# A change to a kernel

A Trainium2 kernel in raw Bass. Each change is traced through the code before it is run; then its result is given, and at the end why.

## The inputs

From the reference program:

~~~python
D_MODEL = 2048
BATCH = 1
SEQ = 256
DEPTH = 2
N_A_LAYERS = DEPTH // 2
N_B_LAYERS = DEPTH - N_A_LAYERS
SSM_WIDTH = D_MODEL // 2
SSM_GROUP = 16
SSM_GROUPS = SSM_WIDTH // SSM_GROUP
SSM_STATE = 64
DT_MIN = 0.001
DT_MAX = 0.1
N_HEADS = 16
HEAD_DIM = 128
N_KV_HEADS = 4
HEADS_PER_KV = N_HEADS // N_KV_HEADS
ATTN_WIDTH = N_HEADS * HEAD_DIM
KV_WIDTH = N_KV_HEADS * HEAD_DIM
N_BRANCH = 3
CMP_BLOCK = 32
CMP_STRIDE = 16
SEL_BLOCK = 64
N_SELECT = 16
WINDOW = 512
Q_BLOCK = 64
B_IN_WIDTH = ATTN_WIDTH * (1 + N_BRANCH) + N_BRANCH * N_HEADS
LN_EPS = 1e-5
DEEPNORM_ALPHA = (2 * DEPTH) ** 0.25
DEEPNORM_BETA = (8 * DEPTH) ** -0.25
MASK_VALUE = -1e30
FORCE_SCORE = 1e6
DEPTH_2 = 1
EPS = 1e-6
CHUNK = 64
A_HEADS = 8
A_DK = 128
A_DV = 128
A_WIDTH = A_HEADS * A_DV
B_QK_HEADS = 4
B_V_HEADS = 8
B_DK = 128
B_DV = 128
B_WIDTH = B_V_HEADS * B_DV
CONV = 4
B_CONV_CH = 2 * B_QK_HEADS * B_DK + B_WIDTH
MIX_WIDTH = A_WIDTH + B_WIDTH
P_HEADS = 8
N_KEYS = 128
P_DKEY = 256
def setup_inputs(seed=0):
    out = dict(first_inputs(seed))
    for name, value in second_inputs(seed + 1).items():
        if name != "x":
            out[name + "_2"] = value
    return out
def setup_inputs(seed=0):
    import zlib
    import numpy as np
    out = dict(_drawn_inputs(seed))
    spreads = {}
    factors = {'a_lam_re': 64.0,
     'a_lam_im': 29.016,
     'a_log_dt': 31.488,
     'a_b_re': 34.808,
     'a_b_im': 36.864,
     'a_c_re': 34.184,
     'a_c_im': 34.304,
     'a_b_glu': 61.037,
     'cmp_pos_k': 64.0,
     'cmp_pos_v': 8.0,
     'hgrn_norm_g_2': 57.886,
     'gdn_norm_g_2': 58.392,
     'final_norm_g_2': 24.596,
     'ffn_norm_g_2': 19.873}
    for name, (base, spread) in spreads.items():
        noise = np.random.default_rng([zlib.crc32(name.encode()), seed]).standard_normal(out[name].shape)
        drawn = base * np.exp(spread * noise) if base else spread * noise
        out[name] = jnp.asarray(drawn.astype(out[name].dtype))
    for name, factor in factors.items():
        out[name] = (out[name] * factor).astype(out[name].dtype)
    return out
~~~

## The kernel

This version passes the check below. Parts that the changes do not touch are left out, as marked.

~~~python
import itertools
from collections import namedtuple
from contextlib import ExitStack
import numpy as np
import concourse.bass as bass
from concourse import mybir
F32 = mybir.dt.float32
F32R = mybir.dt.float32r
BF16 = mybir.dt.bfloat16
U32 = mybir.dt.uint32
ALU = mybir.AluOpType
ACT = mybir.ActivationFunctionType
AX = mybir.AxisListType
P = 128
T = 256
# ... lines 16 to 22 left out
BANKS = 3
BANK = 512
# ... lines 25 to 29 left out
NCMP, CSTRIDE, CBLOCK = (T - 32) // 16 + 1, 16, 32
# ... lines 31 to 33 left out
ALPHA = 4.0 ** 0.25
# ... lines 35 to 46 left out
AT_B_OUT = AT_B_IN + N_B_IN
# ... lines 48 to 82 left out
Stage = namedtuple("Stage", "sync tensor scalar vector gpsimd last_rows last_squares", defaults=(None,) * 3)
# ... lines 84 to 86 left out
    before = c - SLOTS
# ... lines 88 to 93 left out
    def __call__(self, ins, sem=None):
        sem = self.own if sem is None else sem
# ... lines 96 to 99 left out
class Kernel:
    def __init__(self, nc, ctx, ins, out):
        self.nc, self.ctx, self.ins, self.out, self.part = nc, ctx, ins, out, []
# ... lines 103 to 109 left out
        self.bank_free = self.sem("bank_free")
        self.cleared = self.sem("semaphores_cleared")
        (self.rows_done, self.rows_drained, self.first_in, self.normed, self.turned, self.flattened, self.x_high,
         self.x_low, self.x_packed) = (self.sem("next_" + n) for n in
                                       "rows_done rows_drained first_pieces normed turned flattened x_high x_low "
                                       "x_packed".split())
        self.kept = []
        self.issued = 0
        self.vstep, self.astep, self.gstep = self.sem("vector_step"), self.sem("scalar_step"), self.sem("pool_step")
# ... lines 119 to 122 left out
        self.part = []
    def sem(self, name):
        handle = self.nc.alloc_semaphore(name)
        self.part.append(handle)
        return handle
    def owned(self):
        own, self.part = self.part, []
# ... lines 130 to 139 left out
    def at(self, off, n):
        assert WORK0 + off + n <= MEM, (off, n)
        return self.mem[:, WORK0 + off:WORK0 + off + n]
    def split_x(self, low, at=0, n=KC * T):
        return self.rounded[:, X_HIGH + at:X_HIGH + at + n], self.at(low, n // 2).bitcast(BF16)
    def split_small(self, low, n, at=0):
# ... lines 146 to 151 left out
    def stepper(self, eng, own):
        key = id(own)
        if key not in self.steps:
            self.steps[key] = Steps(eng, own)
        self.steps[key].eng = eng
        return self.steps[key]
    def stream(self, sp, upto, ahead=RAW):
        upto = min(PIECES * upto + ahead, PIECES * AT_EXPERTS + RAW)
        while self.issued < upto:
# ... lines 161 to 164 left out
            src = self.ins[name]
            groups = (end - i) // RAW
            if i >= RAW and groups >= 2 and not PIECES * AT_GLU <= i < PIECES * AT_A_OUT:
                with sp.Fori(0, groups) as g:
                    for j in range(RAW):
                        sp.wait_ge(self.low_done, g * RAW + (i + j - RAW + 1))
                        sp.dma_start(self.raw(ring(i + j) % RAW),
                                     src[bass.ds(g * RAW + (i + j + shift), 1)].rearrange("a p n -> (a p) n")
                                     ).then_inc(self.landed[ring(i + j) % RAW], 16)
                self.issued += groups * RAW
            else:
                if i >= RAW:
                    sp.wait_ge(self.low_done, i - RAW + 1)
                sp.dma_start(self.raw(ring(i) % RAW), src[source(i) + shift]).then_inc(self.landed[ring(i) % RAW], 16)
# ... lines 179 to 217 left out
        t, part = divmod(c, PIECES)
# ... lines 219 to 242 left out
    def split_and_drain(self, eng, first, n, split, emit=None):
        def pieces(c, g):
            for part in range(PIECES):
                split(eng, PIECES * (first + c) + part, g, PIECES * BANKS)
# ... lines 247 to 283 left out
class FirstTile:
# ... lines 285 to 291 left out
        for part in range(PIECES):
# ... lines 293 to 295 left out
    def turn(self, pe, src, tt, h):
        k = self.k
        pe.wait_ge(k.normed, 4 * self.index + 2 * tt + h + 1)
        for q in (2 * h, 2 * h + 1):
            if tt:
                pe.wait_ge(k.flattened, 8 * self.index + q + 1)
            for i in range(4):
                at = tt * D + (4 * q + i) * P
                mm = k.nc.tensor.transpose(k.ps[:, self.banks[q], i * P:(i + 1) * P], src[:, at:at + P], k.ident)
            mm.then_inc(k.turned, 1)
# ... lines 306 to 320 left out
    def flatten(self, act, tt, q):
        k = self.k
        act.wait_ge(k.turned, 8 * self.index + 4 * tt + q + 1)
# ... lines 324 to 343 left out
class Residual:
# ... lines 345 to 351 left out
        at = PIECES * (self.first + j)
        return range(at + (0 if j else RAW), at + PIECES)
    def drained(self, j):
        return self.first + j + 1 + BANKS
    def fetch(self, sp, upto):
        for i, (to, name, layer) in enumerate(self.loads):
            self.k.stream(sp, self.first + 2 + 2 * i, ahead=0)
            src = self.k.ins[name]
            sp.dma_start(to, src if layer is None else src[layer]).then_inc(self.rows_in, 16)
# ... lines 361 to 368 left out
        for part in range(2):
# ... lines 370 to 400 left out
    def last_rows(self, dve, v, tt):
        k, n = self.k, self.n
        t = self.first + n - 1
        at = tt * D + (n - 2) * 256
# ... lines 405 to 416 left out
        at = tt * D + (n - 1) * 256
# ... lines 418 to 427 left out
        else:
            out.then_inc(k.bank_free, 1)
            dve.wait_ge(k.bank_free, self.drained(n - 1))
# ... lines 431 to 434 left out
        at = tt * D + j * 256
        a(self.k.nc.scalar.activation(self.stats[:, 64:320], self.dst[:, at:at + 256], ACT.Square,
                                      accum_out=self.stats[:, self.n * tt + j:self.n * tt + j + 1]), self.squared)
    def last_squares(self, act, a, tt):
# ... lines 439 to 443 left out
        else:
            act.wait_ge(k.bank_free, self.drained(self.n - 1))
# ... lines 446 to 454 left out
    def high(self, act):
        k, n = self.k, self.n
        a = k.stepper(act, k.astep)
        def squares(j):
            act.wait_ge(k.bank_free, self.drained(j))
# ... lines 460 to 467 left out
    def low(self, dve):
        k, n = self.k, self.n
        v = k.stepper(dve, k.vstep)
        def rows(a, j):
            return a.rearrange("p (a n) -> p a n", a=TT)[:, :, j * 256:(j + 1) * 256]
        for j in range(n):
            for c in self.pieces(j):
                k.low(dve, c)
            if 0 < j < n - 1:
# ... lines 477 to 482 left out
                if self.scale != 1.0:
                    dve.wait_ge(k.bank_free, self.drained(j - 1))
# ... lines 485 to 490 left out
STEP = 4
# ... lines 492 to 500 left out
def s5_mixer(k):
# ... lines 502 to 505 left out
    names = "lr li ldt dt lrdt x r half mag sh am1 inv t0 t1 m2 m4 dec p0 p1 p2 p3 zero".split()
# ... lines 507 to 513 left out
    for block, of in ((cs1, "c s ns"), (power[0], "cr ci nci"), (power[1], "ar ai nai")):
        for i, name in enumerate(of.split()):
# ... lines 516 to 534 left out
    xs, z_done, g_high, g_low, sig_done, y_done, y_high, y_low = (k.sem(n) for n in (
        "x_rows z_silu g_high g_low sigmoids y_gated y_high y_low").split())
# ... lines 537 to 541 left out
    loaded, consts, bc_in, skip_in = (k.sem(n) for n in "s5_params consts_landed s5_matrices s5_channels".split())
    dt_ready, angle, trig, negated, cleared, b_in_dense, c_in_dense, dense_ready, expanded, based, coefs = (
        k.sem(n) for n in ("dt_ready angle_ready trig_ready c_negated cleared b_dense c_dense dense_ready expanded "
                           "bases coefficients").split())
# ... lines 546 to 551 left out
    powers, turned, b_copied, c_powers = (k.sem(n) for n in "b_powers b_turned b_copied c_powers".split())
    gel = k.at(S5_GEL, 2048)
    NEAR = STEP - 1
# ... lines 555 to 558 left out
    s_sum, s_read, m_sum, decay, decay_wide, m_copied, m_ready, h_ready, y_sum, gelu_done = (k.sem("s5_" + n) for n in (
        "group_sums sums_read kernels_sum decay decay_wide kernels_copied kernels_ready states_ready y_sum gelu").split())
    S_BANK, Y_BANK = (4, 0), (4, 6)
# ... lines 562 to 577 left out
    def scalar(act):
        a = k.stepper(act, k.astep)
# ... lines 580 to 598 left out
        def make_dense(out, src, sem):
            for part in range(2):
                for f in range(2):
                    ins = nc.scalar.copy(dense_of(out, part, f), own(src, part, f))
            ins.then_inc(sem, 1)
        def expand(n):
# ... lines 605 to 607 left out
            if n in (2, 3):
                act.wait_ge(turned, 4 * n)
# ... lines 610 to 616 left out
        def turned_out(l):
            for n in range(4):
                act.wait_ge(turned, 4 * l + n + 1)
# ... lines 620 to 626 left out
        def drain(t):
            act.wait_ge(k.multiplied, PIECES * (t + 1))
            dst, src = uz[:, t * BANK:(t + 1) * BANK], ps[:, t % BANKS, :]
            if t < N_A_IN // 2:
                dst = dst.rearrange("p (b l n) -> p b l n", b=2, l=STEP)
                src = src.rearrange("p (b n l) -> p b l n", b=2, l=STEP)
            nc.scalar.copy(dst, src).then_inc(k.bank_free, 1)
# ... lines 634 to 652 left out
        for h in range(2):
            for s in range(4):
                rows = slice(32 * s, 32 * s + 32)
                dst = mats[h].rearrange("p (n c) -> p n c", c=P)[rows, :, 32 * s:32 * s + 32]
                src = ps[rows, 2 + h, 0:4 * NEAR * 32].rearrange("p (n c) -> p n c", c=32)
                nc.scalar.copy(dst, src).then_inc(m_copied, 1)
# ... lines 659 to 672 left out
        for h in range(2):
            act.wait_ge(y_sum, 2 * h + 2)
            for n in range(2):
                j = 4 * h + 2 * n
                dst = gel[:, j * T:(j + 2) * T].rearrange("p (b n l) -> p b l n", b=2, l=STEP)
                src = ps[:, Y_BANK[h] + n, :].rearrange("p (b l n) -> p b l n", b=2, l=STEP)
                nc.scalar.activation(dst, src, ACT.Gelu_apprx_tanh).then_inc(gelu_done, 1)
# ... lines 680 to 700 left out
    def tensor(pe):
        def turn(l):
            src = (bb, b2)[min(l, 1)]
# ... lines 704 to 706 left out
            for n in range(4):
                if l:
                    pe.wait_ge(b_copied, 4 * (l - 1) + n + 1)
                for j in range(4):
                    at = n * BANK + j * P
                    mm = nc.tensor.transpose(ps[:, 4 + n, j * P:(j + 1) * P], src[:, at:at + P], k.ident)
                mm.then_inc(turned, 1)
# ... lines 714 to 833 left out
    def gpsimd(pool):
        g = k.stepper(pool, k.gstep)
        tt = nc.gpsimd.tensor_tensor
        for a in (bb, ct[1], ct[2], ct[3], mats[1]):
            nc.gpsimd.memset(a, 0.0).then_inc(cleared, 1)
        g(nc.gpsimd.memset(q["zero"], 0.0))
        wide = lambda a, n: a.unsqueeze(1).to_broadcast([P, n, 32])
        blocks = lambda a: a.rearrange("p (n i) -> p n i", i=32)
        of = lambda a, i: a[:, 32 * i:32 * i + 32]
        def double(src, dst):
            g(tt(blocks(p96), blocks(src), wide(of(src, 0), 3), ALU.mult))
            g(tt(q["p3"], of(src, 1), of(src, 1), ALU.mult))
            g(tt(of(dst, 0), of(p96, 0), q["p3"], ALU.subtract))
            return tt(dst[:, 32:96], p96[:, 32:96], p96[:, 32:96], ALU.add)
        pool.wait_ge(based, 1)
        g(tt(q["ns"], q["zero"], q["s"], ALU.subtract))
        g(double(cs1, cs2))
        g(tt(q["m2"], q["mag"], q["mag"], ALU.mult))
        pool.wait_ge(based, 2)
        g(tt(q["nci"], q["zero"], q["ci"], ALU.subtract), coefs)
        g(tt(q["nai"], q["zero"], q["ai"], ALU.subtract), coefs)
        g(tt(blocks(power[2]), blocks(cs2), wide(q["m2"], 3), ALU.mult), coefs)
        g(tt(blocks(p96), blocks(power[2]), wide(q["ar"], 3), ALU.mult))
        g(tt(blocks(power[3][:, 32:96]), blocks(power[1][:, 32:96]), wide(of(power[2], 0), 2), ALU.mult))
        g(tt(of(power[3], 0), of(power[2], 2), q["ai"], ALU.mult))
        g(tt(power[3], power[3], p96, ALU.add), coefs)
        g(double(cs2, cs4))
        g(tt(q["m4"], q["m2"], q["m2"], ALU.mult))
        order = lambda a: a.rearrange("p (h j s) -> p h s j", j=4, s=4)
        flat = lambda a: a.rearrange("p (h s j) -> p h s j", s=4, j=4)
        g(nc.gpsimd.tensor_copy(flat(q["dec"]), order(q["m4"])), decay)
        g(nc.gpsimd.tensor_copy(flat(level[0]), order(cs4)), coefs)
        for n in range(5):
            g(double(level[n], level[n + 1]), coefs)
    def vector(dve):
        v = k.stepper(dve, k.vstep)
# ... lines 870 to 889 left out
        for part in TWO_PI[1:]:
# ... lines 891 to 918 left out
        def turn_by(n, src, block, conjugate=False):
# ... lines 920 to 922 left out
            v(tt(out, f4(src), block[:, 0:32].unsqueeze(1).unsqueeze(3).to_broadcast([P, 2, 32, 16]), ALU.mult))
            low(1)
            v(tt(f4(tmp), f4(src), (by[:, ::-1] if conjugate else by).unsqueeze(3).to_broadcast([P, 2, 32, 16]),
# ... lines 926 to 1028 left out
    def last_rows(dve, v, tt_):
# ... lines 1030 to 1045 left out
    return Stage(sync=sync, scalar=scalar, tensor=tensor, gpsimd=gpsimd, vector=vector, last_rows=last_rows)
# ... lines 1047 to 1049 left out
ATT_SRC, GATE_LOW, ATT_OUT, OUTS = ATT + 1024, ATT + 4992, ATT + 3776, 7
# ... lines 1051 to 1065 left out
def attention(k, before):
# ... lines 1067 to 1079 left out
    src = [k.at(ATT_SRC + CBLOCK * n_cmp * i, CBLOCK * n_cmp) for i in range(2)]
# ... lines 1081 to 1091 left out
    w_in, g_sum, g_done = (k.sem("gate_" + n) for n in "weights sum done".split())
    k_in, v_in, small_in, src_ready, hid_sum, hid_out, out_sum, c_out = (k.sem("cmp_" + n) for n in (
        "k_weights v_weights small_weights raised hidden_sum hidden_gelu sum copied").split())
    (masks, c_scores, c_raised, c_exp, c_norm, s_ready, m_ready, e_ready, turned, c_turned, pt_ready, ct_ready, o_ready,
     o_read, z_ready, y_ready, full, split) = (k.sem("att_" + n) for n in (
         "masks cmp_scores cmp_raised cmp_exp cmp_norm scores_ready max_ready probs_ready turned cmp_turned "
         "turned_copied cmp_copied out_ready out_read z_ready y_ready y_turned y_high").split())
    pre, h1, moments = k.at(12288, 4096), k.at(H1, 4096), k.at(LN_ST + 48, 16)
    var, root = (k.sem("ln1_" + n) for n in "var root".split())
    def drained(s):
        return AT_KV + s + 1 + BANKS
# ... lines 1103 to 1110 left out
        at = (tile + g // 2) * BANK + kb * 256 + (g % 2) * HD
        return kv[:, at:at + HD]
    low = k.sem("att_y_low")
    tail = Residual(k, 2, AT_B_OUT, N_B_OUT, yT, k.at(H1, 4096), ALPHA, k.at(Z + 4096, 4096), k.at(LN2_ST, 96),
# ... lines 1115 to 1117 left out
    def sync(sp):
# ... lines 1119 to 1127 left out
        tail.fetch(sp, AT_IN2)
    def tensor(pe):
        at = [PIECES]
# ... lines 1131 to 1150 left out
        def turn(i):
# ... lines 1152 to 1164 left out
            mm.then_inc(turned, 1)
# ... lines 1166 to 1188 left out
        for part in range(PIECES - 1):
# ... lines 1190 to 1195 left out
        for part in range(PIECES):
            tile.products(pe, 1, part)
        small_product(k, tile.flat, w_gate, 48, 64, ps[:, 3, :], 1).then_inc(g_sum, 1)
        for n, p in enumerate(AT_HID):
# ... lines 1200 to 1204 left out
            for l in range(16 * part, 16 * part + 16):
                mm = nc.tensor.matmul(ps[:, 4 + i, 0:n_cmp], w1[i][:, l * P:(l + 1) * P],
                                      src[i][:, l * n_cmp:(l + 1) * n_cmp], start=(l == 0), stop=(l == CBLOCK - 1))
# ... lines 1208 to 1219 left out
        for j in range(HEADS // 2):
            upto(AT_CSCORES + PIECES * j)
            pe.wait_ge(c_out, 2)
            pe.wait_ge(k.bank_free, drained(N_KV + j))
# ... lines 1224 to 1248 left out
        tail.part(pe, 0, low, 2)
# ... lines 1250 to 1252 left out
        tail.part(pe, 1, low, 4)
# ... lines 1254 to 1256 left out
        tail.part(pe, 2, low, 6)
        tail.part(pe, 3, low, 8)
        tail.multiply(pe)
    def scalar(act):
        a = k.stepper(act, k.astep)
        at = [PIECES]
# ... lines 1263 to 1276 left out
        def exps(i):
# ... lines 1278 to 1280 left out
            if i >= 2:
                act.wait_ge(turned, i - 1)
# ... lines 1283 to 1287 left out
        def copy(i):
            tt, h = STEPS[i]
            act.wait_ge(turned, i + 1)
# ... lines 1291 to 1304 left out
        def silu(m, b0, b1):
            act.wait_ge(k.bank_free, drained(N_KV + 8 + 3 * m + b1 - 1))
# ... lines 1307 to 1318 left out
        for part in range(PIECES):
# ... lines 1320 to 1339 left out
        for p in range(AT_STEP[0], n_pieces + 1):
# ... lines 1341 to 1352 left out
            if p in AT_Z:
                silu(AT_Z.index(p), 0, 3)
            if p == n_pieces - 2:
                drain(N_ATT - 2)
                silu(HEADS // 2 - 1, 0, 2)
        def y_high(j):
            act.wait_ge(full, j + 1)
            act.wait_ge(k.multiplied, first + n_pieces - 3 + j // 2)
            nc.scalar.copy(mh[:, j * BANK:(j + 1) * BANK], ps[:, Y_BANKS[j], :]).then_inc(split, 1)
        tail.first_high(act)
# ... lines 1363 to 1365 left out
        silu(HEADS // 2 - 1, 2, 3)
        for j in range(3, 8):
            y_high(j)
        tail.high(act)
    def vector(dve):
        v = k.stepper(dve, k.vstep)
        tt_ = nc.vector.tensor_tensor
        at = [PIECES]
# ... lines 1374 to 1377 left out
        def raise_source(i):
            dve.wait_ge(small_in, 64)
            dve.wait_ge(k.bank_free, drained(2 * i + 1))
            tiles = kv[:, 2 * i * BANK:(2 * i + 2) * BANK].rearrange("p (h t) -> p h t", t=T)
            places = src[i].rearrange("p (l h b) -> p l h b", l=CBLOCK, h=KVH)
# ... lines 1383 to 1437 left out
        for tt in range(TT):
            before.last_rows(dve, v, tt)
# ... lines 1440 to 1445 left out
        for part in range(PIECES):
# ... lines 1447 to 1482 left out
        def y_low(j):
            dve.wait_ge(split, j + 1)
            tt_(ml[:, j * BANK:(j + 1) * BANK], ps[:, Y_BANKS[j], :], mh[:, j * BANK:(j + 1) * BANK].bitcast(F32),
                ALU.subtract).then_inc(low, 1)
        tail.first_low(dve)
# ... lines 1488 to 1494 left out
        tail.low(dve)
    return Stage(sync=sync, tensor=tensor, scalar=scalar, vector=vector, last_rows=tail.last_rows)
BDK = 128
MIX_LOW, H3 = 32768, 34816
FFN_G, FFN_ST, FIN_SQ = 4096, 6144, 6656
H2, MIX = 0, 4096
AF, AQ, AI = 8192, 10240, 12288
PRB, QKV, TOK = 14336, 18432, 22528
CM, UM, TM, QM = 14336, 6144, 18432, 20480
NM, AM, QKT = 26624, 28672, 30720
MASKS, GDN_SMALL, BA, W_BETA, BETA_LOW = 32768, 34176, 34752, 34784, 35040
# ... lines 1506 to 1517 left out
def second_mixers(k, before):
# ... lines 1519 to 1524 left out
    ln_var, ln_root, h2_ready, rows_summed, msq_ready, rms_root = (k.sem("ln2_" + n) for n in (
        "var root rows sums means rms_root").split())
    tile = FirstTile(k, 1, xT, k.at(FLAT2, 4096), k.at(FIRST2, 4096), (4, 5, 6, 7), PACKED2)
    first, n_pieces = PIECES * AT_IN2, PIECES * N_IN2
    w, ba = k.at(W_BETA, KC * 16), k.at(BA, 32)
    src, qkv, tok, cw = k.at(PRB, 4096), k.at(QKV, 4096), k.at(TOK, 4096), k.at(GDN_SMALL, 64)
# ... lines 1531 to 1534 left out
    small = {name: sm[:, 16 + 16 * i:32 + 16 * i] for i, name in enumerate(
        "beta x relu low ex g gc ekd egc bg ss rs root na".split())}
# ... lines 1537 to 1541 left out
    m3 = lambda a: a.rearrange("p (n s) -> p n s", s=P)
    h3 = lambda a: a.rearrange("p (h d) -> p h d", h=BVH)
    half = lambda a, f: a[:, f * 1024:(f + 1) * 1024]
    wide = lambda b: ps[:, b:b + 2, :].rearrange("p b n -> p (b n)")
    tok4 = tok.rearrange("p (t c d) -> p t c d", t=TT, d=P)
    qk4 = tok4[:, :, 0:8, :]
    v_of = lambda tt: tok[:, tt * D + 1024:(tt + 1) * D]
    spread = lambda name, tt: small[name][:, tt * 8:tt * 8 + 8].unsqueeze(2).to_broadcast([P, BVH, P])
    aq, af = k.at(AQ, 2048), k.at(AF, 2048)
    qa, ka, hb, ktok, en = (k.at(o, 2048) for o in (QA, KA, HB, KTOK, EN))
    reset = k.at(RESET, 1024)
    st = [k.at(HG_ST + 1024 * i, 1024) for i in range(2)]
    att = [k.at(HG_ATT + 1024 * i, 1024) for i in range(2)]
    fac, lg, tri = k.at(HG_FAC, 64), k.at(HG_LG, 64), k.at(HG_TRI, CH)
    lb, oml = lg[:, 48:56], lg[:, 56:64]
    chunks = lambda a: a.rearrange("p (n c) -> p n c", c=CH)
    gains, nst, sq = k.at(GAINS, 256), k.at(NORM_ST, 160), k.at(SQ, 1024)
    z = [k.at(ZA, 2048), k.at(ZB, 2048)]
# ... lines 1560 to 1567 stand in the diff
         "gc_rows rows_read diffs exps small_exp values_scaled").split())
    (kk_sum, n_ready, c_ready, q_sum, q_copied, du_sum, t_done, u_done, first_turned, u_turned, qk_sum, qk_read) = (k.sem("gs_" + n) for n in (
        "kk_sum n_ready c_ready q_sum q_copied du_sum t_done u_done c0_turned u_turned qk_sum qk_read").split())
    (vn_sum, vn_ready, kd_ready, o_sum, s_sum, s_ready, ks_sum, r_ready, qs_sum, qs_read, o0_out, o1_out) = (
        k.sem("go_" + n) for n in (
            "values_sum values kd_ready out_sum state_sum state ks_sum r_ready qs_sum qs_read out0_copied out1").split())
    (lb_exp, sig, f_ready, logged, centred, exps, scaled, kturned, kt_ready, att_ready, att_masked, ds_ready,
     ho_ready, hs_ready, fac_in, ho_copied) = (k.sem("hg_" + n) for n in (
         "lb_ready sigmoids f_ready log_f centred exps scaled turned k_tokens att_ready att_masked ds_ready "
         "out_ready state_ready fac_in out_copied").split())
    head_squared = k.sem("gg_head_squares")
    squared, mean, root, gated, full, split = (k.sem("gn_" + n) for n in
                                               "squares means roots gated mix_turned mix_high".split())
    def drained(s):
        return AT_IN2 + s + 1 + BANKS
    def kind(n):
        return "channel" if n < 16 * PIECES else "token"
    low = k.sem("mix_low")
    tail = Residual(k, 3, AT_OUT2, N_OUT2, mixT, k.at(H2, 4096), 1.0, k.at(H3, 4096), k.at(FFN_ST, 320),
                    ((k.at(FFN_G, 2048), "ffn_norm_g_2", None),))
    MIX_TURN, MIX_BANKS = (0, 1, 2, 4, 5, 3, 6, 7), (4, 5, 6, 7, 3, 4, 5, 6)
    def sync(sp):
        tile.fetch(sp)
        sp.dma_start(w, k.ins["w_beta"]).then_inc(w_in, 16)
        sp.dma_start(cw, k.ins["conv_w"]).then_inc(conv_in, 16)
# ... lines 1593 to 1599 left out
        tail.fetch(sp, AT_WQ)
    def tensor(pe):
        at = [PIECES]
# ... lines 1603 to 1611 left out
        def turn(n):
            b, tt = divmod(n, 2)
            bank = 4 + n if n < 4 else 3
            pe.wait_ge(silu, 4 * b + 4)
            if n < 4:
                pe.wait_ge(gr_read, 1)
            else:
                pe.wait_ge(copied, n)
            for j in range(4):
                c = 4 * b + j
                mm = nc.tensor.transpose(ps[:, bank, j * P:(j + 1) * P], qkv[:, c * T + tt * P:c * T + tt * P + P],
                                         k.ident)
            mm.then_inc(turned, 1)
# ... lines 1625 to 1639 left out
        for part in range(PIECES):
# ... lines 1641 to 1645 left out
        for part in range(PIECES):
            tile.products(pe, 1, part)
        small_product(k, tile.flat, w, 16, 16, ps[:, 3, :], 1).then_inc(b_sum, 1)
# ... lines 1649 to 1663 left out
        pe.wait_ge(copied, 4)
# ... lines 1665 to 1761 left out
        pe.wait_ge(k.bank_free, drained(19))
# ... lines 1763 to 1806 left out
        tail.part(pe, 0, low, 2)
        for i in range(5, 8):
            turn_mix(i)
        tail.part(pe, 1, low, 6)
        tail.part(pe, 2, low, 6)
        tail.part(pe, 3, low, 8)
        tail.multiply(pe)
    def scalar(act):
        a = k.stepper(act, k.astep)
        at = [PIECES]
        def drain(s):
            act.wait_ge(k.multiplied, first + PIECES * (s + 1))
            bank = ps[:, (AT_IN2 + s) % BANKS, :]
            if s < 20:
                base = PRB + 512 * s if s < 8 else (AF, AQ, AI)[s // 4 - 2] + 512 * (s % 4)
                if s == 0:
                    act.wait_ge(conv_in, 16)
                for j in (2 * s, 2 * s + 1) if s < 8 else ():
                    nc.scalar.mul(qkv[:, j * T:(j + 1) * T], bank[:, (j % 2) * T:(j % 2) * T + T],
                                  cw[:, 4 * j + 3:4 * j + 4])
                ins = nc.scalar.copy(k.at(base, 512), bank)
            else:
                dst = z[1 if s < 24 else 0].rearrange("p (t n) -> p t n", t=TT)
                ins = nc.scalar.activation(dst[:, :, 256 * (s % 4):256 * (s % 4) + 256],
                                           bank.rearrange("p (t n) -> p t n", t=TT), ACT.Silu)
            ins.then_inc(k.bank_free, 1)
        def upto(p):
            for n in range(at[0], min(p + HIGH_AHEAD, n_pieces)):
                k.high(act, first + n)
                if n >= PIECES + HIGH_AHEAD and (n - HIGH_AHEAD) % PIECES == 0:
                    drain((n - HIGH_AHEAD) // PIECES - 1)
# ... lines 1838 to 1847 stand in the diff
            act.wait_ge(turned, n + 1)
            nc.scalar.copy(tok[:, tt * D + b * BANK:tt * D + (b + 1) * BANK],
                           ps[:, 4 + n if n < 4 else 3, :]).then_inc(copied, 1)
        def head_squares(n):
            b, tt = divmod(n, 2)
            act.wait_ge(gr_sum, 1)
            act.wait_ge(copied, n + 1)
            for j in range(4):
                at, own = tt * 8 + 4 * b + j, tt * D + b * BANK + j * P
                nc.scalar.activation(xt[:, at * P:(at + 1) * P], tok[:, own:own + P], ACT.Square,
                                     accum_out=small["ss"][:, at:at + 1]).then_inc(head_squared, 1)
        def square(tt, h):
            own = k.half_row(tt, h)[0]
            act.wait_ge(h2_ready, 2 * tt + h + 1)
            a(nc.scalar.activation(xn[:, own], h2[:, own], ACT.Square,
                                   accum_out=row_sums[:, 2 * tt + h:2 * tt + h + 1]), rows_summed)
        def mean_root(tt):
# ... lines 1865 to 1879 left out
        for part in range(PIECES):
            tile.high(act, part)
            upto(part + 1)
        for part in range(PIECES):
            tile.pack(act, nc.scalar.copy, part)
        upto(AT_BETA + 1)
        act.wait_ge(b_sum, 1)
# ... lines 1887 to 1899 left out
        convolved(0)
# ... lines 1901 to 1908 left out
        convolved(1)
# ... lines 1910 to 1913 left out
        convolved(2)
        head_squares(0)
        upto(21)
        convolved(3)
# ... lines 1918 to 1929 left out
        convolved(4)
        upto(31)
        convolved(5)
# ... lines 1933 to 1936 left out
        for lv in range(1, NL):
            for f in range(2):
# ... lines 1939 to 1942 left out
                if i in (3, 5):
                    upto(AT_LEVELS + 2 * i + 1)
                    convolved(6 + i // 4)
# ... lines 1946 to 1960 left out
        act.wait_ge(k.bank_free, drained(11))
# ... lines 1962 to 1996 left out
            for n in range(2):
                a(nc.scalar.copy(mix[:, tt * D + n * BANK:tt * D + (n + 1) * BANK], ps[:, 6 + n, :]), ho_copied)
            squares(0, tt)
        upto(AT_CHUNKS + CHUNK_GAP * HG_CH)
        roots(0)
        upto(n_pieces)
        for s in range((n_pieces - 1 - HIGH_AHEAD) // PIECES, N_IN2 - 1):
            drain(s)
        def mix_high(i):
            b = MIX_TURN[i]
            act.wait_ge(full, i + 1)
            act.wait_ge(k.multiplied, first + n_pieces - 3 + b // 2)
            nc.scalar.copy(mh[:, b * BANK:(b + 1) * BANK], ps[:, MIX_BANKS[i], :]).then_inc(split, 1)
        tail.first_high(act)
        for i in range(3):
            mix_high(i)
        drain(N_IN2 - 1)
# ... lines 2014 to 2033 stand in the diff
        at = [PIECES]
        def upto(p):
            for n in range(at[0], min(p + LOW_AHEAD, n_pieces)):
                k.low(dve, first + n)
# ... lines 2038 to 2045 stand in the diff
            for n in range(3):
                s = 3 - n
                v(stt(out=y[:, s:], in0=x[:, 0:T - s], scalar=wj[n], in1=y[:, s:], op0=ALU.mult, op1=ALU.add),
                  conv if n == 2 else None)
        def by_product(dst, f, b):
            two = half(dst, f).rearrange("p (h r s) -> p h r s", h=BQH, r=2)
            return tt_(two, ps[:, b, :].rearrange("p (h s) -> p h s", h=BQH).unsqueeze(2).to_broadcast(
                [P, BQH, 2, P]), two, ALU.mult)
        def level_mask(lv, f):
            mask = levels[:, lv * P:(lv + 1) * P].unsqueeze(1).to_broadcast([P, 8, P])
            v(tt_(m3(half(cm, f)), m3(half(nm, f)), mask, ALU.mult), c_ready)
        g, b, g_x = k.at(LN2_G, 2048), k.at(LN2_B, 2048), k.at(RMS_G, 2048)
        def mean_square(tt):
            dve.wait_ge(rows_summed, 2 * tt + 2)
            v(tt_(msq[:, tt:tt + 1], row_sums[:, 2 * tt:2 * tt + 1], row_sums[:, 2 * tt + 1:2 * tt + 2], ALU.add))
            v(ts_(msq[:, tt:tt + 1], msq[:, tt:tt + 1], 1.0 / D, EPS, ALU.mult, ALU.add), msq_ready)
        def scale_rows(tt):
# ... lines 2063 to 2072 left out
        before.last_rows(dve, v, 0)
        k.norm_moments(v, k.at(LN2_ST, 96), 48, moments, 0, ln_var)
        layer_norm(0)
        before.last_rows(dve, v, 1)
# ... lines 2077 to 2083 left out
        for part in range(PIECES):
# ... lines 2085 to 2117 left out
        dve.wait_ge(conv_in, 16)
# ... lines 2119 to 2153 left out
        convolve(10)
        dve.wait_ge(copied, 4)
        dve.wait_ge(head_squared, 16)
        v(ts_(small["ss"], small["ss"], EPS, None, ALU.add), ss_in)
        upto(27)
        dve.wait_ge(ss_root, 1)
        v(nc.vector.reciprocal(small["rs"], small["root"]))
        q_rs = th(small["rs"])[:, :, 0:4]
        v(ts_(q_rs, q_rs, float(BDK) ** -0.5, None, ALU.mult))
        for tt in range(TT):
            v(tt_(qk4[:, tt], qk4[:, tt], small["rs"][:, tt * 8:tt * 8 + 8].unsqueeze(2).to_broadcast([P, 8, P]),
                  ALU.mult), normed)
            upto(27)
        convolve(11)
        upto(30)
        for f in range(2):
            dve.wait_ge(kk_sum, f + 1)
# ... lines 2171 to 2177 stand in the diff
        for f in range(2):
            v(tt_(m3(half(tm, f)), eye, m3(half(cm, f)), ALU.subtract), t_done)
            upto(34 + f)
        for f in range(2):
            dve.wait_ge(first_turned, f + 1)
            v(tt_(m3(half(um, f)), eye, m3(wide(4 + 2 * f)), ALU.subtract), u_done)
            level_mask(1, f)
            upto(36 + f)
        for lv in range(1, NL):
            for f in range(2):
                i = 2 * (lv - 1) + f
                upto(AT_LEVELS + 2 * i)
                if lv > 1:
                    dve.wait_ge(u_turned, i - 1)
                    v(nc.vector.tensor_copy(half(tm, f), wide(6)), t_done)
                dve.wait_ge(du_sum, i + 1)
                v(tt_(half(um, f), half(um, f), wide(4), ALU.subtract), u_done)
                if lv < NL - 1:
                    upto(AT_LEVELS + 2 * i + 1)
                    level_mask(lv + 1, f)
                if i == 1:
# ... lines 2199 to 2205 stand in the diff
                    dve.wait_ge(copied, 8)
                    v(tt_(tok4[:, tt, 8:16, :], tok4[:, tt, 8:16, :],
                          small["beta"][:, tt * 8:tt * 8 + 8].unsqueeze(2).to_broadcast([P, 8, P]), ALU.mult),
                      v_scaled)
                if i == 10:
                    kt = tok[:, 512:1024].rearrange("p (h d) -> p h d", h=BQH).unsqueeze(2).to_broadcast(
                        [P, BQH, 2, P])
                    ek = small["ekd"][:, 0:8].rearrange("p (h r) -> p h r", r=2).unsqueeze(3).to_broadcast(
                        [P, BQH, 2, P])
                    v(tt_(kd.rearrange("p (h r d) -> p h r d", h=BQH, r=2), kt, ek, ALU.mult), kd_ready)
        upto(AT_READ)
        dve.wait_ge(ks_sum, 1)
        v(tt_(h3(r), h3(wide(6)), spread("bg", 1), ALU.mult))
        v(tt_(r, v_of(1), r, ALU.subtract), r_ready)
        dve.wait_ge(qs_sum, 1)
        v(tt_(h3(oq), h3(wide(4)), spread("egc", 1), ALU.mult), qs_read)
        upto(AT_OUT1 - 1)
# ... lines 2223 to 2248 left out
        for f in range(2):
            upto(AT_OUT1 + 13 + 2 * f)
            dve.wait_ge(k.bank_free, drained(15))
# ... lines 2252 to 2276 left out
        def gate(i, tt, at=0, n=1024):
# ... lines 2278 to 2305 left out
        dve.wait_ge(k.bank_free, drained(23))
# ... lines 2307 to 2314 left out
            upto(AT_CHUNKS + CHUNK_GAP * HG_CH + 4 + tt)
        upto(n_pieces)
        def gates_of(n):
            dve.wait_ge(k.bank_free, drained(24 + n))
            for tt in range(TT):
                gate(0, tt, 256 * n, 256)
        def mix_low(i):
            b = MIX_TURN[i]
            dve.wait_ge(split, i + 1)
            tt_(ml[:, b * BANK:(b + 1) * BANK], ps[:, MIX_BANKS[i], :],
                mh[:, b * BANK:(b + 1) * BANK].bitcast(F32), ALU.subtract).then_inc(low, 1)
        for n in range(3):
            gates_of(n)
        tail.first_low(dve)
        for i in range(3):
            mix_low(i)
        gates_of(3)
# ... lines 2332 to 2338 stand in the diff
WG, HN_LOW, YACC = 0, 32768, H3
QRY, SUBK, SC, CAND = 8192, 12288, 14336, 18432
TOPS = 22528
LOWEST = -3.0e38
LEAD, HELD = 16, 5
STORED = LEAD - HELD
HELD_BANK = (2, 3, 4, 5, 0)
PER_GROUP = 4
GATE_GROUPS = T // PER_GROUP
E1T, E2T, GT = (YACC + T * i for i in range(3))
GROWS, GCOLS, GDIST = YACC + 768, YACC + 2304, YACC + 3840
GATE_BANK = (6, 7, 1)
CANDS = 80
SECTIONS = ((0, 0, 2, 16), (32, 2, 2, 8), (48, 4, 4, 4), (64, 8, 8, 2))
def sixteen(k, v, values, out, index):
    vector = k.nc.vector
    v(vector.max(out[:, 0:8], values))
# ... lines 2356 to 2359 left out
def peer(k, before):
# ... lines 2361 to 2364 left out
    k.spilled, f_mean, f_root = (k.sem("fn_" + n) for n in "rows_spilled means roots".split())
    tile = FirstTile(k, 2, hT, k.at(FLAT3, 4096), k.at(FIRST3, 4096), (4, 5, 6, 7), PACKED3)
    final, f_rows = k.at(10240, 4096), k.at(8192, 2048)
    fin_in, fin_squared, fin_mean, fin_root, fin_recip, fin_scaled, out_first, out_second, out_stored = (
        k.sem("fin_" + n) for n in "rows squares means roots reciprocals scaled first second stored".split())
# ... lines 2370 to 2376 left out
    at = lambda i, n=512: k.at(TOPS + 512 * i, n)
# ... lines 2378 to 2394 left out
    keys_in, copied, sums, raised, e_done, chosen, turned, e_out, indexed, spread = (k.sem("pq_" + n) for n in (
        "keys copied sums raised exps chosen turned turned_out indices_ready values_spread").split())
    dist = [k.at(GDIST + P * b, P) for b in range(2)]
    rows_ready, last_row, third_row, cols_ready, product, placed, merged = (k.sem("gm_" + n) for n in (
        "rows_ready last_row_ready third_row_ready cols_ready product placed merged").split())
    stored, gelu_done, gated, g_high, g_low, y_full, y_free, reloaded = (k.sem("ex_" + n) for n in (
        "stored gelu_done gated g_high g_low y_full y_free rows_reloaded").split())
# ... lines 2402 to 2405 left out
    PER = 2 * PIECES * BODY
# ... lines 2407 to 2435 left out
    def sync(sp):
        def load(c, tile, part, m=0, looped=False):
            sp.wait_ge(k.low_done, m * PER + (c - RAW + 1))
            at_ = PIECES * tile + part
            src = (k.ins["experts"][bass.ds(m * PER + at_, 1)].rearrange("a p n -> (a p) n") if looped
                   else k.ins["experts"][at_])
            sp.dma_start(k.raw(c % RAW), src).then_inc(k.landed[c % RAW], 16)
# ... lines 2443 to 2466 left out
    def tensor(pe):
        def scores(h):
            pe.wait_ge(k.bank_free, AT_WQ + h + 1 + BANKS)
            if h >= 5:
                pe.wait_ge(copied, h - 4)
# ... lines 2472 to 2477 left out
        def up_piece(c, part, bank, m=0, looped=False, early=False):
# ... lines 2479 to 2507 left out
        def turn(i):
            pe.wait_ge(chosen, i + 1)
            if i == 0:
                pe.wait_ge(copied, PH)
# ... lines 2512 to 2514 left out
            mm.then_inc(turned, 1)
# ... lines 2516 to 2566 left out
        for part in range(PIECES - 1):
# ... lines 2568 to 2571 left out
        for part in range(PIECES):
# ... lines 2573 to 2596 left out
    def scalar(act):
        a = k.stepper(act, k.astep)
# ... lines 2599 to 2602 left out
        def copy(h):
            act.wait_ge(sums, h + 1)
            nc.scalar.copy(sc.rearrange("p (t n) -> p t n", t=TT)[:, :, h * 256:(h + 1) * 256],
                           ps[:, 3 + h % 5, :].rearrange("p (t n) -> p t n", t=TT)).then_inc(copied, 1)
# ... lines 2607 to 2668 left out
        for part in range(PIECES):
# ... lines 2670 to 2732 left out
    def vector(dve):
        v = k.stepper(dve, k.vstep)
        tt_, ts_ = nc.vector.tensor_tensor, nc.vector.tensor_scalar
# ... lines 2736 to 2742 left out
        def best_keys(h):
            dve.wait_ge(copied, h + 1)
# ... lines 2745 to 2747 left out
        for tt in range(TT):
            before.last_rows(dve, v, tt)
# ... lines 2750 to 2760 left out
        for part in range(PIECES):
            k.low(dve, PIECES * (AT_WQ + 1) + part)
            tile.low(dve, part)
        for h in range(2, PH):
            for n in range(PIECES):
                k.low(dve, PIECES * (AT_WQ + h) + n)
                if h >= 3:
                    if n == 0:
                        dve.wait_ge(copied, h - 2)
                    best_row(h - 3, n)
        low(2)
        dve.wait_ge(copied, PH - 2)
# ... lines 2773 to 2797 left out
        def pick(n, op, dst):
# ... lines 2799 to 2808 left out
            for src, to in ((hits, pairs), (pairs, fours), (fours, eights)):
                two = src.rearrange("p (m two i) -> p m two i", two=2, i=TOPK)
                v(tt_(r3(to), two[:, :, 0, :], two[:, :, 1, :], ALU.add))
                if src is hits:
# ... lines 2813 to 2830 left out
        for i, dst in enumerate((e2t, e1t, gt)):
            dve.wait_ge(turned, i + 1)
# ... lines 2833 to 2920 left out
        for part in range(PIECES):
# ... lines 2922 to 2925 left out
        for part in range(1, PIECES):
# ... lines 2927 to 2930 left out
        at = slice(D + 3 * BANK, 2 * D)
# ... lines 2932 to 2935 left out
    def gpsimd(pool):
        pool.wait_ge(e_out, 3)
        for n in range(GATE_GROUPS):
            b, t = n % 3, n * PER_GROUP + PER_GROUP - 2
            if n >= 3:
                pool.wait_ge(product, n - 2)
            nc.gpsimd.tensor_scalar(rows[b][:, 2 * P:3 * P], k.iota, e1t[:, t:t + 1], gt[:, t:t + 1], ALU.is_equal,
                                    ALU.mult).then_inc(third_row, 1)
    return Stage(sync=sync, tensor=tensor, scalar=scalar, vector=vector, gpsimd=gpsimd)
def program(k):
# ... lines 2946 to 2950 left out
    third = second_mixers(k, second)
    third_sems = k.owned()
    k.hand_on(second_sems)
    last = peer(k, third)
    with k.nc.Block() as block:
        @block.sync
        def _(sp):
# ... lines 2958 to 2960 left out
            third.sync(sp)
# ... lines 2962 to 2964 left out
        def _(pe):
            first.tensor(pe)
            second.tensor(pe)
            pe.wait_ge(k.cleared, 1)
            third.tensor(pe)
            pe.wait_ge(k.cleared, 2)
            last.tensor(pe)
        @block.scalar
        def _(act):
            first.scalar(act)
            second.scalar(act)
            act.wait_ge(k.cleared, 1)
            third.scalar(act)
            act.wait_ge(k.cleared, 2)
            last.scalar(act)
        @block.gpsimd
        def _(pool):
# ... lines 2982 to 2988 stand in the diff
            first.vector(dve)
            second.vector(dve)
            dve.wait_ge(k.cleared, 1)
            third.vector(dve)
            dve.wait_ge(k.cleared, 2)
            last.vector(dve)
def host_arrays(v):
    f = np.float32
    v = {name: np.asarray(a) for name, a in v.items()}
    def tiles(w, width):
        kk, n = w.shape
        w = w.reshape(PIECES, kk // P // PIECES, P, n // width, width).transpose(3, 0, 2, 1, 4)
        return w.reshape(PIECES * (n // width), P, PIECE)
    def rows(a):
        n, m = a.shape
        return a.reshape(n // P, P, m).transpose(1, 0, 2).reshape(P, -1)
    def spread(a):
# ... lines 3006 to 3065 left out
def build(nc, shapes):
    ins = {name: nc.dram_tensor(name, shape, F32, kind="ExternalInput").ap() for name, shape in shapes.items()}
# ... lines 3068 to 3078 left out
~~~

## The check

Each version is built for the chip and then run in the instruction-level simulator with its race detector on. The run must end, and the outputs must be finite and agree with the reference within bounds. A version can fail by a data race, a semaphore race, a deadlock, NaN or inf, wrong values, a read of memory that it has not written, or a refusal by the build. The simulator fills memory that was never written with NaN and refuses most reads of bytes that still belong to an earlier tile. The race detector takes semaphore waits and drains, with what follows from them, as order. Queue order serves between TensorE's matmuls and transposes, except in the row-tile case below; on another engine it does not order a compute instruction's write after an earlier compute instruction's read, whatever the distance. It also counts as data races, when nothing orders them, two engines on one PSUM bank and 32-partition quadrant, reads included; two matmuls from different row tiles of one tiling mode into one bank and quadrant; and two Pool instructions in which different Q7 cores both read or both write the same 16 partitions, the cores being counted from each operand's start partition. A wait on an engine's compute instruction covers its earlier compute instructions. Most reads of SBUF or PSUM bytes last written under another tensor's name are refused, padding included.

## Change 1, to the kernel above

~~~diff
--- before.py
+++ after.py
@@ -1560,8 +1560,8 @@
     mixT = mh, ml = k.split_x(MIX_LOW)
     w_in, b_sum, ba_ready, conv_in, masks_in, row_in, lb_in, gains_in = (k.sem("mx_" + n) for n in (
         "beta_weights beta_sum beta_copied conv_weights masks rows lower_bounds gains").split())
-    conv, conv_pool, silu, turned, copied = (k.sem("cv_" + n) for n in
-                                             "convolved convolved_on_pool silu turned copied".split())
+    conv, silu, turned, copied = (k.sem("cv_" + n) for n in
+                                             "convolved silu turned copied".split())
     (beta_exp, soft_in, soft_exp, soft_add, soft_ln, a_exp, ss_in, ss_root, normed, qk_turned, qk_copied, gc_in, gc_sum,
      gc_copied, gb_ready, gr_sum, gr_read, d_ready, d_exp, e_ready, v_scaled) = (k.sem("gg_" + n) for n in (
          "beta low exp one_plus log a_exp squares roots normed qk_turned qk_copied g_ready gc_sum gc_copied g_spread "
@@ -1838,10 +1838,7 @@
             at[0] = max(at[0], min(p + HIGH_AHEAD, n_pieces))
         def convolved(s):
             for j in (2 * s, 2 * s + 1):
-                if j % 4 == 3:
-                    act.wait_ge(conv_pool, j // 4 + 1)
-                else:
-                    act.wait_ge(conv, j - j // 4 + 1)
+                act.wait_ge(conv, j + 1)
                 nc.scalar.activation(qkv[:, j * T:(j + 1) * T], qkv[:, j * T:(j + 1) * T], ACT.Silu).then_inc(silu, 1)
         def turn_out(n):
             b, tt = divmod(n, 2)
@@ -2014,20 +2011,6 @@
         for i in range(3, 8):
             mix_high(i)
         tail.high(act)
-    def gpsimd(pool):
-        g = k.stepper(pool, k.gstep)
-        tt_ = nc.gpsimd.tensor_tensor
-        part = k.at(W_BETA, T)
-        pool.wait_ge(conv_in, 16)
-        pool.wait_ge(b_sum, 1)
-        for j in range(3, 16, 4):
-            pool.wait_ge(k.bank_free, drained(j // 2))
-            x, y = src[:, j * T:(j + 1) * T], qkv[:, j * T:(j + 1) * T]
-            wj = [cw[:, 4 * j + n:4 * j + n + 1] for n in range(4)]
-            for n in range(3):
-                s = 3 - n
-                g(tt_(part[:, s:], x[:, 0:T - s], wj[n].to_broadcast([P, T - s]), ALU.mult))
-                g(tt_(y[:, s:], y[:, s:], part[:, s:], ALU.add), conv_pool if n == 2 else None)
     def vector(dve):
         v = k.stepper(dve, k.vstep)
         tt_, ts_, stt = nc.vector.tensor_tensor, nc.vector.tensor_scalar, nc.vector.scalar_tensor_tensor
@@ -2038,8 +2021,6 @@
             at[0] = max(at[0], min(p + LOW_AHEAD, n_pieces))
         def convolve(j):
             upto(2 * j + 6 - j % 2)
-            if j % 4 == 3:
-                return
             dve.wait_ge(k.bank_free, drained(j // 2))
             x, y = src[:, j * T:(j + 1) * T], qkv[:, j * T:(j + 1) * T]
             wj = [cw[:, 4 * j + n:4 * j + n + 1] for n in range(4)]
@@ -2171,7 +2152,6 @@
             v(by_product(nm, f, 4 + f), n_ready)
         upto(31)
         eye = k.ident.unsqueeze(1).to_broadcast([P, 8, P])
-        dve.wait_ge(conv_pool, 2)
         for f in range(2):
             level_mask(0, f)
             upto(32 + f)
@@ -2199,7 +2179,7 @@
                     for tt in range(TT):
                         dve.wait_ge(qk_sum, tt + 1)
                         v(by_product(am, tt, 6 + tt), qk_read)
-                if i in (0, 2, 3):
+                if i in (0, 2, 3, 4):
                     convolve(12 + max(0, i - 1))
                 if i in (8, 9):
                     tt = i - 8
@@ -2332,7 +2312,7 @@
         for i in range(3, 8):
             mix_low(i)
         tail.low(dve)
-    return Stage(sync=sync, tensor=tensor, scalar=scalar, gpsimd=gpsimd, vector=vector, last_rows=tail.last_rows,
+    return Stage(sync=sync, tensor=tensor, scalar=scalar, vector=vector, last_rows=tail.last_rows,
                  last_squares=tail)
 def token_head(k, base, tt, h):
     return k.at(base + (h // 2) * BANK + tt * 256 + (h % 2) * P, P)
@@ -2982,7 +2962,6 @@
             first.gpsimd(pool)
             k.clear(pool, first_sems, PIECES * (AT_KV + 2))
             k.clear(pool, second_sems, PIECES * (AT_IN2 + 2))
-            third.gpsimd(pool)
             last.gpsimd(pool)
         @block.vector
         def _(dve):
~~~

### Trace

1. Hunks in order.
 - Semaphores: `conv_pool` is no longer allocated; `conv` stays.
 - Scalar `convolved(s)`: the two-way wait becomes `act.wait_ge(conv, j + 1)`.
 - `gpsimd` of the third stage is removed: Pool's products for j = 3, 7, 11, 15, scratch `part` at W_BETA, waits on `conv_in`, `b_sum`, `bank_free`.
 - Vector `convolve(j)`: the early return for `j % 4 == 3` goes.
 - Vector: `dve.wait_ge(conv_pool, 2)` before `level_mask(0, f)` goes.
 - Vector level loop: `if i in (0, 2, 3, 4)` adds a call at i = 4.
 - `Stage(...)` without `gpsimd`, and `third.gpsimd(pool)` removed.

2. Names. Every printed use of `conv_pool` (allocation, scalar wait, Pool step, vector wait) is removed. `Stage` has default None for its last fields only: `defaults=(None,) * 3` covers `gpsimd last_rows last_squares`, so omitting `gpsimd` builds. The program no longer calls `third.gpsimd`, so None is never called.

3. Which j does the vector engine now convolve, and in what order? The level loop gives 12 + max(0, i-1): i=0 gives 12, i=2 gives 13, i=3 gives 14, i=4 gives 15. Printed before it are `convolve(10)` and `convolve(11)`. Calls 0 to 9 are in left-out lines. The old scalar formula `j - j // 4 + 1` gives 12 at j=14, so the old twelve increments came from all j outside 3, 7, 11, 15. Whether 3 and 7 are called in the left-out lines is not shown. The early return after `upto` was written for calls with such j, and `convolve(11)` is one of them. If they are called in ascending order, the count after j is j+1, with one `conv` increment per j at n == 2. Scalar's j=0 waits 1, j=7 waits 8, j=15 waits 16: total 16, matching 16 calls.

4. Mixed incrementers? `conv` is incremented only by `v(... conv if n == 2 else None)` on the vector engine. There is one source, so no wait can be met by differing increments.

5. Are the new operands legal and written? For j=15, `x` is src columns 3840..4096 (PRB, up to 18432), `y` the same columns of qkv. Scalar `drain(7)` writes both: `nc.scalar.mul(qkv[...])` for j = 14, 15 and the copy to PRB + 3584. Vector waits `bank_free` at `drained(7)`. The increment sits on the later copy, and a wait on a compute instruction covers the earlier compute instructions on that engine. `cw` is loaded before `dve.wait_ge(conv_in, 16)`, which stands ahead of the convolutions. The stt takes a [P,1] fp32 scalar with two SBUF tensors, the form the other twelve already use, starting at partition 0 in all operands.

6. In-place accumulation: three stt per j, each reading `y` just written. The Trainium skill's Vector page says the DRAIN does not make a same-engine read-after-write safe, so a wait is needed. Each goes through the stepper `v`; its body is partly left out, but the n = 0 to 2 chain is wrapped identically for every j, and the change adds no new form of call.

7. Does removing `wait_ge(conv_pool, 2)` open a race? CM = 14336 with 2048 columns covers src j = 0..7. Vector's `level_mask(0, f)` writes `cm`. The former foreign readers were Pool's j = 3 and 7. Those reads are now vector's own, followed by further stepped operations and waits before the mask. TM = 18432 covers qkv j = 0..7, whose silu and transposes follow `conv` through scalar and `silu`. Both dependencies keep a path.

8. Can anything overwrite src j=15 (18176..18432) or qkv j=15 (22272..22528) before i = 4? QM starts at 20480, and its extent is in left-out lines. In the old code the only printed wait ordering anything after Pool's fourth block was scalar's j=15 wait inside `convolved(7)`, at scalar's i = 5. A later writer therefore had to be ordered behind that wait, which now waits `conv` 16, the vector's j=15. The path carries over. `kd`, written at i = 10 on vector, comes later too.

9. Deadlock at the end: scalar at i = 5 waits for `conv` 16, made by vector at i = 4. Before it, vector i = 4 waits `u_turned` 3, `du_sum` 5, and `upto(AT_LEVELS + 9)`. `du_sum` 5 can depend on scalar work of i = 4, which precedes scalar's i = 5. The low pieces need high pieces; scalar has run `upto(AT_LEVELS + 11)` immediately before `convolved(7)`. Inside `convolve(15)`, `upto(35)` adds at most early pieces, and `drained(7)` is long past. If scalar's hidden work at i = 5 needs vector's i = 5, vector has already passed `convolve(15)` by then. No cycle.

10. Deadlock at j = 11: scalar `convolved(5)` now waits `conv` 12, which vector reaches after `dve.wait_ge(ss_root, 1)`. Formerly it needed `convolve(10)` and Pool. Question: is `ss_root` produced by scalar before `convolved(5)`? Its producer is in left-out lines, either 1918 to 1929 or 1933 to 1936. `ss_in` comes after `head_squared` 16, whose calls begin with `head_squares(0)` ahead of `upto(21)`. The twelve-line gap before `convolved(4)` has room for the remaining head squares and the root; the placement is not printed. The pieces agree: vector's `upto(27)` is below scalar's `upto(31)`. This item stays open, with no printed line showing a cycle.

11. Deadlock at j = 3 and 7: `convolve(3)` calls `upto(11)`, one piece beyond `convolve(2)`'s 10. `convolve(7)` calls `upto(19)`, under scalar's `upto(21)` before `convolved(3)`. For j = 3, scalar's `upto` before `convolved(1)` is left out. Drain of s = 1 already forces scalar highs past p = 8, with HIGH_AHEAD on top. The vector call already existed with its `upto`, so only scalar's wait is later. No cycle is shown.

12. Pool after the removal: it clears the first and second semaphores, then goes to `last.gpsimd`, which starts with `pool.wait_ge(e_out, 3)`. If `e_out` is one of the handed-on second semaphores, Pool cleared it itself, by its own prior instruction. The third stage's Pool waits were on third-stage names, so nothing in the last stage depended on them. W_BETA was scratch for Pool only after `b_sum`; dropping that write removes a hazard.

13. Weighing. The arithmetic is the same three taps, done as one fused instruction each, so values stay within bounds. The riskiest new access is vector's read of src j=15 at i = 4, closed by `dve.wait_ge(k.bank_free, drained(j // 2))` and, for later writers, by scalar's `act.wait_ge(conv, j + 1)`. The remaining doubt is the unprinted place of `ss_root` relative to `convolved(5)`, which would be a hang. The printed lines point to a version that passes.

Verdict before the run: it passes the check (chance of passing: 88 in 100).

### Result

The version passed the check.

## Why change 1 passed

A near version deadlocked:

~~~text
DeadlockException: Deadlock detected!
simulate(): machine quiescent with 19 timeline(s) still parked — deadlock:
  core 0 I-11575: parked on SemWait { wait: SyncWait { sync_type: semaphore, id: 243, ant_name: Some("gs_q_copied"), wait_mode: sem_ge_imm, wait_value: Some(7), wait_reg: None }, receive_overhead_ns: 12 }
  core 0 I-28125: parked on SemWait { wait: SyncWait { sync_type: semaphore, id: 214, ant_name: Some("cv_convolved"), wait_mode: sem_ge_imm, wait_value: Some(16), wait_reg: None }, receive_overhead_ns: 8 }
[cut]
~~~

From that version to this one:

~~~diff
--- before.py
+++ after.py
@@ -2180,5 +2180,5 @@
                         dve.wait_ge(qk_sum, tt + 1)
                         v(by_product(am, tt, 6 + tt), qk_read)
-                if i in (0, 2, 3):
+                if i in (0, 2, 3, 4):
                     convolve(12 + max(0, i - 1))
                 if i in (8, 9):
~~~

Each `convolved(s)` on the scalar engine now waits `act.wait_ge(conv, j + 1)`, which for j = 15 is 16. Every one of the sixteen vector blocks must therefore run and post its single increment, given by `conv if n == 2 else None`. With the Pool block gone, nobody else convolves j = 15. The easiest break is leaving out that last call. The line that keeps it right is `if i in (0, 2, 3, 4):` with `convolve(12 + max(0, i - 1))`, giving 12, 13, 14 and 15.

The near version had `(0, 2, 3)`: 12, 13 and 14, so `conv` stops at 15. Its message shows an instruction parked on `cv_convolved` for value 16, which is the scalar wait in `convolved(7)`, called at scalar's i = 5 by `convolved(6 + i // 4)`. The instruction parked on `gs_q_copied` for 7 is likely a consumer of scalar copies queued behind that wait; its line is left out.

Vector reaches its i = 4 before it needs anything from scalar after `convolved(7)`, so the added call closes no cycle. The deciding rule, that a `wait_ge` needs a count some increments can reach, comes from the code and the message.

On a chip. No chip run of this version is shown, and a pass in the simulator leaves that open.

The trace in hindsight. Step 3 decided it, counting `convolve` 12 to 15 against scalar's last wait of 16, and step 9 placed the last call before scalar's i = 5. One sentence of step 12 is false: the third stage's Pool waits were not all on third-stage names, since `pool.wait_ge(k.bank_free, drained(j // 2))` waited on the kernel-wide `bank_free`, as step 1 lists. 

Step 3 rested on left-out lines for the calls of j = 3 and 7. The pass settles that they are made, since sixteen increments are needed. Step 10 guessed at where `ss_root` is produced, and step 11 lacked scalar's `upto` before `convolved(1)`; the pass shows neither hangs. Steps 6 and 8 relied on the unseen stepper body and the unseen extent of QM; the race detector reported nothing there. Step 9's unseen scalar work at i = 5 made no cycle.

To carry over. When blocks move from one engine to another and their two semaphores become one, list every call of the block on the new engine and check that the total of increments reaches the largest wait. Then check that the last call comes before the producer needs anything queued behind that wait.
